# A change to a kernel

A Trainium2 kernel in raw Bass. Each change is traced through the code before it is run; then its result is given, and at the end why.

## The inputs

From the reference program:

~~~python
D_MODEL = 2048
BATCH = 1
SEQ = 256
DEPTH = 2
PLE_DIM = 256
EPS = 1e-6
RW_HEAD_DIM = 64
RW_WIDTH = D_MODEL // 4
RW_HEADS = RW_WIDTH // RW_HEAD_DIM
RW_DECAY_RANK = 32
RW_AAA_RANK = 32
RW_GATE_RANK = 96
RW_LN_EPS = 64e-5
RW_COLS = 3 * RW_WIDTH + RW_DECAY_RANK + RW_AAA_RANK + RW_GATE_RANK
GD_HEAD_DIM = 128
GD_WIDTH = 3 * D_MODEL // 8
GD_HEADS = GD_WIDTH // GD_HEAD_DIM
GD_CONV = 5
GD_CHUNK = 64
GD_COLS = 4 * GD_WIDTH + 4 * GD_HEADS
ML_V_DIM = 128
ML_QK_DIM = 64
ML_WIDTH = D_MODEL - RW_WIDTH - GD_WIDTH
ML_HEADS = ML_WIDTH // ML_V_DIM
ML_CHUNK = 64
ML_GATE_CAP = 15.0
ML_COLS = 2 * ML_HEADS * ML_QK_DIM + 2 * ML_WIDTH + 4 * ML_HEADS
N_IN = RW_COLS + GD_COLS + ML_COLS
D_FF = 11 * D_MODEL // 4
FFN_CONV = 3
kernel_name = "hybrid_rwkv7_gdn_mlstm_encoder"
~~~

The reference program's inputs, by name, type and shape:

~~~text
x: float32 [1, 256, 2048]
p: float32 [2, 1, 256, 256]
norm_mix: float32 [2, 2048]
w_in: float32 [2, 2048, 7120]
rw_shift_mu: float32 [2, 2, 1696]
rw_w0: float32 [2, 2, 512]
rw_w2: float32 [2, 2, 32, 512]
rw_a0: float32 [2, 2, 512]
rw_a2: float32 [2, 2, 32, 512]
rw_g2: float32 [2, 96, 512]
rw_k_k: float32 [2, 512]
rw_k_a: float32 [2, 512]
rw_r_k: float32 [2, 8, 64]
rw_ln_g: float32 [2, 512]
rw_ln_b: float32 [2, 512]
gd_conv_w: float32 [2, 5, 2304]
gd_a_log: float32 [2, 2, 6]
gd_dt_bias: float32 [2, 2, 6]
gd_norm_g: float32 [2, 128]
ml_i_bias: float32 [2, 2, 6]
ml_f_bias: float32 [2, 2, 6]
ml_norm_g: float32 [2, 768]
w_out: float32 [2, 2048, 2048]
norm_ffn: float32 [2, 2048]
w_up: float32 [2, 2048, 11264]
ffn_conv_w: float32 [2, 3, 11264]
ffn_conv_b: float32 [2, 11264]
w_down: float32 [2, 5632, 2048]
norm_ple: float32 [2, 2048]
w_ple_gate: float32 [2, 2048, 2048]
w_ple_proj: float32 [2, 256, 2048]
norm_final: float32 [2048]
~~~

## The kernel

This version passes the check below. Parts that the changes do not touch are left out, as marked.

~~~python
from contextlib import ExitStack
import math
import concourse.bass as bass
from concourse import mybir
from concourse.bass import ds
F32 = mybir.dt.float32
F32R = mybir.dt.float32r
BF16 = mybir.dt.bfloat16
I16 = mybir.dt.int16
ALU = mybir.AluOpType
ACT = mybir.ActivationFunctionType
AX_X = mybir.AxisListType.X
P = 128
# ... lines 14 to 17 left out
def trunk(nc, x, p, norm_mix, w_in, rw_shift_mu, rw_w0, rw_w2, rw_a0, rw_a2, rw_g2, rw_k_k, rw_k_a,
# ... lines 19 to 21 left out
    DEPTH, D, N_IN = w_in.shape
    T = x.shape[1]
    NT = T // P
    KT = D // P
# ... lines 26 to 34 left out
    FF = w_down.shape[1]
    FT = FF // P
    PLE = p.shape[3]
    assert NT == 2 and GP == MP and rw_a2.shape[2] == RD and 2 * RD <= 64 and GH % 2 == 0 and MH % 2 == 0
    RING, KS = 4, 2
    KSLOTS = KT // KS
# ... lines 41 to 54 left out
        if block[0] == "lora":
            return 2 * RD + P
        return sum(block[3]) if block[3] else (GT_W // 2 if block[0] == "gdt" else MT_W // 4)
    NO = D // 512
    NU = FT // 4
    SL_IN = 0
    SL_OUT = SL_IN + KSLOTS * NB
    SL_UP = SL_OUT + KSLOTS * NO
    SL_DOWN = SL_UP + 2 * KSLOTS * NU
# ... lines 64 to 69 stand in the diff
    rows, NR = {}, 0
    for name, n in (("norm0", KT), ("norm1", KT), ("norm2", KT), ("mu", 6 * RC), ("w0", 2 * RC), ("a0", 2 * RC),
                    ("k_k", RC), ("k_a", RC), ("r_k", RC), ("conv", TAPS * 3 * GH), ("fconv", FTAPS * 2 * FT),
                    ("fbias", 2 * FT), ("mu_wa", 2), ("mu_g", 2)):
        rows[name] = NR
        NR += n
    PT = -(-NR // P)
    with ExitStack() as ctx:
        def mono(ap, k=None):
            return ap.rearrange("p a c -> p (a c)")
# ... lines 80 to 89 left out
        H = sb("H", [P, NT, D])
        ring = sb("ring", [P, RING, KS, 512])
        whi = sb("whi", [P, RING, KS, 512], F32R)
        wlo = sb("wlo", [P, RING, KS, 512], F32R)
        u_place = place
        uhi = sb("uhi", [P, KT, T], F32R)
        ulo = sb("ulo", [P, KT, T], F32R)
        UA = at("UA", [P, KT, T], u_place)
        swa = UA[:, :, :].rearrange("p (k c d) t -> p k d c t", k=2, d=2)
        sc1_place = u_place + 4 * KT * T
# ... lines 100 to 114 left out
        small = sb("small", [P, 16])
# ... lines 116 to 119 left out
        pin = mono(heads[:, PT:PT + NT * PLE // P, :]).rearrange("p (t c) -> p t c", t=NT)
# ... lines 121 to 130 left out
        g_bytes = 4 * FT * T
        ghi = at("ghi", [P, FT, T], arena, F32R)
        glo = at("glo", [P, FT, T], arena + g_bytes, F32R)
# ... lines 134 to 136 left out
        TN = [sb(f"TN{d}", [P, 4, P]) for d in range(2)]
        TT = [sb(f"TT{d}", [P, 4, P]) for d in range(2)]
        XS = [sb(f"XS{d}", [P, 4, P]) for d in range(2)]
# ... lines 140 to 145 left out
        YB = sb("YB", [P, NT, D])
        assert arena + 2 * g_bytes <= place - 8 * D + 4 * RW
        projw = YB[:, :, :].rearrange("p k n -> p (k n)").rearrange("p (k n) -> p k n", k=PLE // P)
# ... lines 149 to 159 left out
        w2sb = YB[0:2 * RD, 0, RW:3 * RW].rearrange("p (d c) -> p d c", d=2)
        g2sb = YB[0:RG, 1, RW:2 * RW]
        ew = [YB[:, 1, RW + 3 * T * d:RW + 3 * T * (d + 1)].rearrange("p (k t) -> p k t", k=3) for d in range(2)]
        ch = YB[:, 0, RW:RW + 6 * T].rearrange("p (k t) -> p k t", k=6)
# ... lines 164 to 169 left out
        msq = mono(KB[1][:, :, :]).rearrange("p (k c) -> p k c", c=P)
# ... lines 171 to 174 left out
        pT = XS[0][:, :, :].rearrange("p a c -> p (a c)").rearrange("p (k t) -> p k t", t=T)
        ps = [ctx.enter_context(nc.psum_tensor(f"ps{i}", [P, 512], F32)) for i in range(8)]
        NAMES = """consts masks h_in rows_in mixp_in pin_in proj_in nf_in row_free mixp_free w2_in mln_in
            landed0 landed1 landed2 landed3 hi_ready lo_ready slot_done par_turned par_ready h_ready h_chunk rms_ready rstd_ready u_ready0 u_ready1 ut_psum ut_hi ut_ready
# ... lines 179 to 189 left out
        S = {n: sem(n) for n in NAMES}
# ... lines 191 to 246 left out
        def _(sp):
            for t in range(NT):
                sp.dma_start(H[:, t, :], x[0, t * P:(t + 1) * P, :]).then_inc(S["h_in"], 16)
            with sp.Fori(0, DEPTH) as L:
                base = sp.snap(L * SL)
                def load(slot, src, w, n):
                    sp.wait_ge(S["lo_ready"], n + (slot + 1))
                    sp.dma_start(ring[:, slot % RING, :, 0:w], src).then_inc(S[f"landed{slot % RING}"], 16)
# ... lines 255 to 262 left out
                for i, b in enumerate(blocks):
                    if i == 1:
                        sp.wait_ge(S["ut_ready"], L * 24 + 8)
# ... lines 266 to 281 left out
                sp.wait_ge(S["ut_ready"], L * 24 + 16)
                sp.dma_start(pin, p[L, 0].rearrange("(t q) c -> q t c", q=P)).then_inc(S["pin_in"], 16)
# ... lines 284 to 287 left out
                for i in range(NO):
                    if i == 1:
                        sp.wait_ge(S["ut_ready"], L * 24 + 24)
# ... lines 291 to 293 left out
            sp.wait_ge(S["h_ready"], 3 * DEPTH + 1)
            sp.dma_start(Z[:, 0:D], norm_final.partition_broadcast(P)).then_inc(S["nf_in"], 16)
            for t in range(NT):
                sp.wait_ge(S["fin_out"], t + 1)
                sp.dma_start(out[0, t * P:(t + 1) * P, :], YB[:, t, :]).then_inc(S["out_done"], 16)
            sp.wait_ge(S["out_done"], 16 * NT)
        @block.gpsimd
        def _(pool):
# ... lines 302 to 336 left out
            with pool.Fori(0, DEPTH) as L:
# ... lines 338 to 351 left out
                with pool.Fori(0, NU) as i:
# ... lines 353 to 355 left out
                    pool.tensor_copy(ghi[:, ds(i * 4, 4), :], up_buf(0))
                    pool.drain()
                    pool.tensor_tensor(glo[:, ds(i * 4, 4), :], up_buf(0), ghi[:, ds(i * 4, 4), :].bitcast(F32),
                                       ALU.subtract).then_inc(S["up_done"], 1)
        @block.tensor
        def _(pe):
            pe.sem_inc(S["slot_done"], RING)
            pe.sem_inc(S["lo_ready"], RING)
# ... lines 364 to 368 left out
            def turn(o_, a):
                n = a.shape[0]
                return pe.transpose(o_, a, ident[0:n, 0:n])
            def slot_wait(base, slot):
                pe.wait_ge(S["lo_ready"], base + (RING + slot + 1))
            def product(o_, a, b, first, last):
                mm(o_, a[0], b[0], first, False)
                mm(o_, a[0], b[1], False, False)
                return mm(o_, a[1], b[0], False, last)
            def wparts(slot, kk, lo, n):
                return tuple(w[:, slot % RING, kk, lo:lo + n] for w in (whi, wlo))
            def turn_rows(src, psum_sem):
                for g in range(4):
                    for t in range(NT):
                        if psum_sem == "ut_psum" and g % 2 == 0:
                            pe.wait_ge(S[f"u_ready{t}"], uq + (g // 2 + 1))
                        for c in range(4):
                            last = turn(ps[2 * g + t][:, c * P:(c + 1) * P], src[:, t, (4 * g + c) * P:(4 * g + c + 1) * P])
                        last.then_inc(S[psum_sem], 1)
            def token_product(hi, lo, slot0, base, kt, bank_of, before=None, after=None, at_slot=None):
                for i in range(NO):
                    if before:
                        before(i)
                    for k in range(kt // KS):
                        slot = slot0 + kt // KS * i + k
                        if at_slot:
                            at_slot(i, k)
                        slot_wait(base, slot)
                        for t in range(NT):
                            for kk in range(KS):
                                c = KS * k + kk
                                last = product(ps[bank_of(i, t)][:, :], (hi[:, c, t * P:(t + 1) * P], lo[:, c, t * P:(t + 1) * P]),
                                               wparts(slot, kk, 0, 512), c == 0, c == kt - 1)
                        last.then_inc(S["slot_done"], 1)
                    if after:
                        after(i)
            def rw_prepare(c, n, stage):
                if stage == 0:
                    pe.wait_ge(S["rw_sq"], n + 1)
                    mm(ps[7][:, 0:T], headones[:], ch[:, 2, :], True, True).then_inc(S["rw_ssq"], 1)
                    for t in range(NT):
                        last = turn(ps[3][:, t * P:(t + 1) * P], ch[:, 0, t * P:(t + 1) * P])
# ... lines 411 to 416 left out
            def invert_start(m2, d):
                pe.wait_ge(S["inv_t1"], m2 + (d + 1))
                for j in range(4):
                    last = turn(ps[4 * d + 1][:, j * P:(j + 1) * P], TT[d][:, j, :])
                last.then_inc(S["inv_t1p"], 1)
            def invert(m2, nt, between=None):
# ... lines 423 to 425 left out
                for lv in range(LEV):
                    for d in range(2):
# ... lines 428 to 431 left out
                        for j in range(4):
                            last = mm(ps[4 * d][:, j * P:(j + 1) * P], nt(d, j), TN[d][:, j, :], True, True)
# ... lines 434 to 442 left out
                            last = mm(ps[4 * d + 2][:, j * P:(j + 1) * P], XS[d][:, j, :], TT[d][:, j, :], True, True)
                        last.then_inc(S["inv_t"], 1)
                    if between and lv in between:
                        between[lv]()
            with pe.Fori(0, DEPTH) as L:
                base = pe.snap(L * SL)
                pe.wait_ge(S["h_ready"], L * 3 + 1)
                pe.wait_ge(S["rows_in"], L * ROWS_TOTAL + ROWS_TOTAL)
                for j in range(PT):
# ... lines 452 to 458 stand in the diff
                    if i >= 2:
                        pe.wait_ge(S["blk_evac"], nb + (i - 1))
                    g = 4 * (i % 2)
                    for k in range(KSLOTS):
                        slot = SL_IN + KSLOTS * i + k
                        if i == 0 and k % 2 == 0:
                            pe.wait_ge(S["ut_ready"], L * 24 + max(4, k + 2))
                        slot_wait(base, slot)
                        for c in range(len(tiles or ())):
                            off = 2 * RD * c if kind == "lora" else P * c
                            for kk in range(KS):
                                u = KS * k + kk
                                last = product(ps[g + c][:, 0:T], wparts(slot, kk, off, P), (uhi[:, u, :], ulo[:, u, :]),
                                               u == 0, u == KT - 1)
                        for t in range(0 if tiles else NT):
                            w = width((kind, b, c0, tiles))
                            for kk in range(KS):
                                u = KS * k + kk
                                last = product(ps[g + t][:, 0:w], (uhi[:, u, t * P:(t + 1) * P], ulo[:, u, t * P:(t + 1) * P]),
                                               wparts(slot, kk, 0, w), u == 0, u == KT - 1)
                        last.then_inc(S["slot_done"], 1)
# ... lines 480 to 502 left out
                def rw_pair(c, more):
# ... lines 504 to 517 left out
                    for d in range(2):
# ... lines 519 to 523 left out
                        for j in range(2):
                            last = turn(ps[4 * d + 3][:, T + j * P:T + (j + 1) * P], KB[d][:, j, F * P:(F + 1) * P])
# ... lines 526 to 588 left out
                for j, rowt in enumerate((TN[0], TT[0])):
                    rr = mono(rowt[0:MH, :, :], 4)
# ... lines 591 to 596 left out
                def ml_pair(n, n2, stage):
                    if stage == 1:
                        pe.wait_ge(S["ml_in"], n + 1)
                        for d in range(2):
                            for h in range(2):
                                last = mm(ps[4 * d + 3][:, h * T:(h + 1) * T], small[mh, 8 + h:9 + h].to_broadcast([MH, P]),
# ... lines 603 to 626 left out
                with pe.Fori(0, GP) as i:
# ... lines 628 to 631 left out
                    for j in range(2):
                        last = mm(ps[j][:, :], ones[:], mono(KB[j][:, :, :], 2), True, True)
                    last.then_inc(S["gd_ssq"], 1)
                    for h in range(2):
                        for t in range(NT):
                            last = turn(ps[2][:, (2 * h + t) * P:(2 * h + t + 1) * P], chg[:, h, t * P:(t + 1) * P])
                    last.then_inc(S["gd_vt"], 1)
                    pe.wait_ge(S["gd_qk"], n + 1)
                    for h in range(2):
                        for t in range(NT):
                            last = turn(ps[3][:, (2 * h + t) * P:(2 * h + t + 1) * P], AR[h][:, t, 0, :])
# ... lines 643 to 663 left out
                    for d in range(2):
# ... lines 665 to 667 left out
                        for h in range(2):
                            last = mm(ps[4 * d][:, h * P:(h + 1) * P], TT[d][:, 2 * h + F, :], TN[d][:, 2 * h + F, :], True, True)
# ... lines 670 to 693 left out
                        last.then_inc(S["gd_us"], 1)
                    for d in range(2):
                        B = 1 - FIRST[d]
                        pe.wait_ge(S["gd_usc"], n2 + (d + 1))
                        for h in range(2):
                            j = 2 * h + B
                            last = mm(ps[4 * d + 3][:, j * P:(j + 1) * P], scores[d][:, 3, j, :], KBt[d][:, h, :], True, True)
                        last.then_inc(S["gd_y"], 1)
                pe.wait_ge(S["gd_done"], L * GP + GP)
# ... lines 703 to 709 stand in the diff
                    n = pe.snap(L * NU + i)
                    la = pe.snap(base + i * (2 * KSLOTS))
                    for g in range(2):
                        pe.wait_ge(S["up_vconv" if g else "up_gconv"], n + 1)
                        for k in range(KSLOTS):
                            slot = SL_UP + KSLOTS * g + k
                            slot_wait(la, slot)
                            for c in range(4):
                                for kk in range(KS):
                                    u = KS * k + kk
                                    last = product(ps[4 * g + c][:, 0:T], wparts(slot, kk, c * P, P),
# ... lines 721 to 739 stand in the diff
                def after(i):
                    if i == 0:
                        pe.wait_ge(S["proj_in"], L * 16 + 16)
                    for t in range(NT):
                        for k in range(PLE // P):
# ... lines 745 to 751 stand in the diff
            def a(o_, i_, f, **kw):
                return act.activation(o_, i_, f, **kw)
            def squares(n, i, junk):
                act.drain()
                act.wait_ge(S["h_chunk"], n + (i + 1))
                for t in range(NT):
                    k = NO * t + i
                    if t:
                        act.drain()
                    a(junk, H[:, t, 512 * i:512 * i + 512], ACT.Square, accum_out=ssum[:, k:k + 1])
            def rms(q):
                for t in range(NT):
                    act.drain()
                    a(small[:, 12:12 + NO], ssum[:, NO * t:NO * (t + 1)], ACT.Copy, accum_out=small[:, t:t + 1])
                act.drain()
                return a(small[:, 2:2 + NT], small[:, 0:NT], ACT.Sqrt, scale=1.0 / D, bias=epsb[:, 0:1])\
                    .then_inc(S["rms_ready"], 1)
            def normalise(q):
                act.wait_ge(S["rstd_ready"], q)
                for h in range(2):
                    cols = slice(h * D // 2, (h + 1) * D // 2)
                    a(YB[:, 1, cols], H[:, 1, cols], ACT.Copy, scale=small[:, 5:6]).then_inc(S["u_ready1"], 1)
            def rsqrt(o_, i_, scale, bias):
                a(o_, i_, ACT.Ln, scale=scale, bias=bias)
                act.drain()
                return a(o_, o_, ACT.Exp, scale=-0.5)
            def rw_prepare(n, n2, stage):
                if stage == 0:
# ... lines 780 to 782 left out
                    a(mono(Vt[:, 2:4, :], 2), ps[3][:, 0:T], ACT.Copy).then_inc(S["rw_vtc"], 1)
                if stage in (1, 2):
                    d = stage - 1
                    act.wait_ge(S["rw_cs"], n2 + stage)
                    a(ew[d][:, 0, :], cs[d][:, :], ACT.Exp, scale=-KAPPA)
                    a(ew[d][:, 1, :], cs[d][:, :], ACT.Exp, scale=KAPPA)
                    a(ew[d][:, 2, :], ew[d][:, 2, :], ACT.Exp, scale=-KAPPA)
                    a(mid[d][:, 3:4], mid[d][:, 2:3], ACT.Exp, scale=-KAPPA).then_inc(S["rw_exp"], 1)
            def t1(m2, between=None):
                for d in range(2):
                    act.wait_ge(S["inv_t1p"], m2 + (d + 1))
                    a(mono(TN[d][:, :, :], 4), ps[4 * d + 1][:, :], ACT.Copy).then_inc(S["inv_tn1"], 1)
                ml = act.snap(m2 * LEV)
                for lv in range(LEV):
                    for d in range(2):
                        if lv < LEV - 1:
                            act.wait_ge(S["inv_t"], ml + (2 * lv + d + 1))
                            a(mono(TN[d][:, :, :], 4), ps[4 * d + 1][:, :], ACT.Copy).then_inc(S["inv_tn"], 1)
                    if lv == LEV - 1:
                        act.wait_ge(S["inv_t"], ml + (2 * lv + 2))
                    a(mono(TT[1][:, :, :], 4), ps[6][:, :], ACT.Copy).then_inc(S["inv_tt1"], 1)
                    if between:
                        between(lv)
            def split_hi(base, landed, first, end):
                for slot in range(first, min(end, SL)):
                    w = slot_width(slot)
# ... lines 809 to 816 stand in the diff
                        if row is None:
                            last = a(uhi[:, 4 * g:4 * g + 4, t * P:(t + 1) * P], bank, ACT.Copy)
                        for c in range(4 if row is not None else 0):
                            k = 4 * g + c
                            last = a(uhi[:, k, t * P:(t + 1) * P], bank[:, c, :], ACT.Copy, scale=par[:, row + k:row + k + 1])
                        last.then_inc(S[hi_sem], 1)
            for i in range(NO - 1):
                squares(0, i, mono(XS[1][:, :, :]))
            with act.Fori(0, DEPTH) as L:
                sl = act.snap(L * SL)
                la = act.snap(L * (16 * SL // RING))
                split_hi(sl, la, 0, AHEAD)
                squares(act.snap(L * (3 * NO)), NO - 1, mono(XS[1][:, :, :]))
                rms(L * 3 + 1)
                normalise(L * 3 + 1)
                NSC = sum(b[0] in ("rw", "lora", "gdq") for b in blocks)
                act.wait_ge(S["par_ready"], L + 1)
                turned_hi("ut_psum", "ut_hi", act.snap(L * 24), rows["norm0"])
                def activated(i):
# ... lines 836 to 839 left out
                    if kind == "lora":
                        a(zlora[0:RD, 0, :], zlora[0:RD, 0, :], ACT.Tanh)
                        a(zlora[0:RG, 1, :], zlora[0:RG, 1, :], ACT.Sigmoid).then_inc(S["lora_act"], 1)
# ... lines 843 to 848 left out
                    if kind == "mlt":
                        z = zmt[:, :, max(MW, MT_W // 4 * b):min(2 * MW, MT_W // 4 * (b + 1))]
                        a(z, z, ACT.Sigmoid).then_inc(S["ml_sig"], 1)
                for i, (kind, b, c0, tiles) in enumerate(blocks):
                    end = SL_IN + KSLOTS * (i + 1)
                    split_hi(sl, la, end - KSLOTS + AHEAD, end + AHEAD)
# ... lines 855 to 858 left out
                    act.wait_ge(S["slot_done"], sl + (RING + end))
                    for c, w in enumerate(tiles):
# ... lines 861 to 864 left out
                        else:
                            col = rows["conv"] + TAPS // 2 * 3 * GH + 3 * b + c
                            sc, dst = par[:, col:col + 1], zgd[:, 3 * b + c, :]
                        last = a(dst, ps[4 * (i % 2) + c][0:w, 0:T], ACT.Copy, scale=sc)
                    last.then_inc(S["blk_scaled"], 1)
                for j, nm in enumerate(("w0", "a0")):
                    for c in range(RC):
                        act.wait_ge(S["lora_psum"], L * 8 + (4 * j + c + 1))
                        for d in range(2):
                            col = rows[nm] + RC * d + c
                            last = a(swa[:, j, d, c, :], ps[4 * j + c][:, d * T:(d + 1) * T], ACT.Sigmoid,
# ... lines 876 to 882 left out
                def gate_factors(lv):
                    if lv == 1:
                        act.wait_ge(S["gd_sp"], L + 1)
                        a(gpar[:, 1, :], gpar[:, 1, :], ACT.Exp)
                        a(gx[:, 1, :, :], gx[:, 1, :, :], ACT.Exp, scale=-1.0)
# ... lines 888 to 890 left out
                        a(gy[:, 1, :, :], gy[:, 0, :, :], ACT.Tanh, scale=1.0 / ML_GATE_CAP).then_inc(S["ml_tanh"], 1)
                    if lv == 3:
                        act.wait_ge(S["ml_f"], L + 1)
                        fg = gy[:, 1, :, 2 * MH:4 * MH]
                        a(fg, fg, ACT.Exp, scale=-1.0)
# ... lines 896 to 920 left out
                a(mgates[:, 2, :, :], mgates[:, 1, :, :], ACT.Exp, scale=-1.0).then_inc(S["ml_expm"], 1)
                def ml_pair(n2, lv):
                    if lv == 2:
                        for d in range(2):
                            act.wait_ge(S["ml_arg"], n2 + (d + 1))
                            a(ml_flat(d), ml_flat(d), ACT.Exp, scale=-1.0).then_inc(S["ml_d"], 1)
                with act.Fori(0, GP) as i:
# ... lines 928 to 931 left out
                    for j in range(2):
                        a(mono(ewg[j], 2), ps[j][:, :], ACT.Ln, bias=epsb[:, 0:1])
                    act.drain()
                    for j in range(2):
                        last = a(ewg[j], ewg[j], ACT.Exp, scale=-0.5)
                    last.then_inc(S["gd_rn"], 1)
                    act.wait_ge(S["gd_vt"], n + 1)
                    a(mono(Vt, 4), ps[2][:, :], ACT.Copy).then_inc(S["gd_vtc"], 1)
                    act.wait_ge(S["gd_kt"], n + 1)
                    a(mono(OT, 4), ps[3][:, :], ACT.Copy).then_inc(S["gd_ktc"], 1)
# ... lines 942 to 945 left out
                    for src, dst, lo, done in (("gd_u", ufg, 0, "gd_uf"), ("gd_us", KBt, T, "gd_usc")):
# ... lines 947 to 949 left out
                        for d in range(2):
                            act.wait_ge(S[src], n2 + (d + 1))
                            a(mono(dst[d][:, :, :], 2), ps[4 * d][:, lo:lo + T], ACT.Copy).then_inc(S[done], 1)
                    act.wait_ge(S["gd_ss"], n + 1)
                    rsqrt(st[:, 2, :], st[:, 1, :], 1.0 / P, epsb[:, 0:1]).then_inc(S["gd_rstd"], 1)
                turned_hi("yt_psum", "yt_hi", act.snap(L * 8))
                for i in range(NO):
                    split_hi(sl, la, SL_OUT + KSLOTS * i + AHEAD, SL_OUT + KSLOTS * (i + 1) + AHEAD)
                    squares(act.snap(L * (3 * NO) + NO), i, mono(XS[1][:, :, :]))
                rms(L * 3 + 2)
                normalise(L * 3 + 2)
                turned_hi("ut_psum", "ut_hi", act.snap(L * 24 + 8), rows["norm1"])
                with act.Fori(0, NU) as i:
                    n = act.snap(L * NU + i)
                    sli = act.snap(L * SL + i * (2 * KSLOTS))
                    lai = act.snap(L * (16 * SL // RING) + i * (16 * 2 * KSLOTS // RING))
                    for g in range(2):
                        end = SL_UP + KSLOTS * (g + 1)
                        split_hi(sli, lai, end - KSLOTS + AHEAD, end + AHEAD)
                        if g == 0:
                            act.wait_ge(S["up_done"], n + 1)
                        act.wait_ge(S["slot_done"], sli + (RING + end))
                        for c in range(4):
                            tap = rows["fconv"] + FTAPS // 2 * 2 * FT + FT * g + c
                            bias = rows["fbias"] + FT * g + c
                            last = a(up_buf(g)[:, c, :], ps[4 * g + c][:, 0:T], ACT.Identity, scale=par[:, ds(i * 4 + tap, 1)],
                                     bias=par[:, ds(i * 4 + bias, 1)])
                        last.then_inc(S["up_vact" if g else "up_gact"], 1)
# ... lines 978 to 997 stand in the diff
        @block.vector
        def _(v):
            v.wait_ge(S["consts"], 1)
            v.wait_ge(S["h_in"], 16 * NT)
            v.sem_inc(S["h_ready"], 1)
            v.sem_inc(S["h_chunk"], NO)
            MUL, ADD, SUB, MAX, MIN = ALU.mult, ALU.add, ALU.subtract, ALU.max, ALU.min
            def norm(q):
                v.wait_ge(S["rms_ready"], q)
                v.reciprocal(small[:, 4:4 + NT], small[:, 2:2 + NT]).then_inc(S["rstd_ready"], 1)
                v.drain()
                for h in range(2):
                    cols = slice(h * D // 2, (h + 1) * D // 2)
                    v.tensor_scalar(YB[:, 0, cols], H[:, 0, cols], small[:, 4:5], None, MUL).then_inc(S["u_ready0"], 1)
            def split_lo(base, first, end):
                for slot in range(first, min(end, SL)):
                    w = slot_width(slot)
# ... lines 1015 to 1022 stand in the diff
                        if row is None:
                            last = v.tensor_tensor(ulo[:, 4 * g:4 * g + 4, t * P:(t + 1) * P], bank,
                                                   uhi[:, 4 * g:4 * g + 4, t * P:(t + 1) * P].bitcast(F32), SUB)
                        for c in range(4 if row is not None else 0):
                            k = 4 * g + c
                            last = v.scalar_tensor_tensor(ulo[:, k, t * P:(t + 1) * P], bank[:, c, :], par[:, row + k:row + k + 1],
                                                          uhi[:, k, t * P:(t + 1) * P].bitcast(F32), MUL, SUB)
                        last.then_inc(S[ready_sem], 1)
            def add_taps(groups):
                for k in range(len(groups[0][2])):
                    for psum, z, taps in groups:
                        off, w = taps[k]
                        lo, hi = max(0, -off), T - max(0, off)
                        last = v.scalar_tensor_tensor(z[:, lo:hi], psum[:, lo + off:hi + off], w, z[:, lo:hi], MUL, ADD)
# ... lines 1037 to 1051 stand in the diff
                v.tensor_tensor(TT[d][:, :, :], nt, bmid(lev[1 - d][:, 0, :], 4), MUL).then_inc(S["inv_t1"], 1)
            def invert(m2, between=None):
                ml = v.snap(m2 * LEV)
                for lv in range(LEV):
                    for d in range(2):
                        v.wait_ge(S["inv_x"], ml + (2 * lv + d + 1))
                        v.tensor_tensor(XS[d][:, :, :], third(ps[4 * d][:, :], 4), bmid(lev[d][:, lv + 1, :], 4), MUL)\
                            .then_inc(S["inv_xs"], 1)
                    v.wait_ge(S["inv_t"], ml + (2 * lv + 1))
                    v.tensor_copy(mono(TT[0][:, :, :], 4), ps[2][:, :]).then_inc(S["inv_tt0"], 1)
                    if between:
                        between(lv)
            def head_squares(fam, sq):
# ... lines 1065 to 1067 left out
                v.tensor_reduce(st[:, 1, :], sq, AX_X, ADD).then_inc(S[fam + "_ss"], 1)
            def head_out(i, n, fam, gain, gate, col):
# ... lines 1070 to 1076 left out
                for t in range(NT):
                    last = v.tensor_tensor(YB[:, t, ds(i * T + col, T)].rearrange("p (h c) -> p h c", h=2), o4[:, :, t, :],
                                           gate(t), MUL)
                last.then_inc(S[fam + "_done"], 1)
            with v.Fori(0, DEPTH) as L:
                sl = v.snap(L * SL)
                split_lo(sl, 0, AHEAD)
# ... lines 1084 to 1087 left out
                for dst, m0, m1, k in ((0, rows["mu"], rows["mu"] + 3 * RC, 3 * RC), (3 * RC, rows["mu_wa"], rows["mu_wa"] + 1, 1),
                                       (3 * RC + 1, rows["mu_g"], rows["mu_g"] + 1, 1)):
                    v.tensor_tensor(mu_mid[:, dst:dst + k], par[:, m0:m0 + k], par[:, m1:m1 + k], ADD)
                v.drain()
                v.tensor_scalar(mu_mid[:, :], mu_mid[:, :], -1.0, 1.0, MUL, ADD).then_inc(S["par_ready"], 1)
                norm(L * 3 + 1)
                turned_lo("ut_hi", "ut_ready", v.snap(L * 24), rows["norm0"])
                nsc = 0
                NSC = sum(b[0] in ("rw", "lora", "gdq") for b in blocks)
                for i, (kind, b, c0, tiles) in enumerate(blocks):
                    g = 4 * (i % 2)
                    end = SL_IN + KSLOTS * (i + 1)
                    split_lo(sl, end - KSLOTS + AHEAD, end + AHEAD)
                    if kind in ("rw", "lora", "gdq"):
                        nsc += 1
                        v.wait_ge(S["blk_scaled"], L * NSC + nsc)
                        groups = []
                        for c, w in enumerate(tiles):
                            if kind == "gdq":
                                z = zgd[:, 3 * b + c, :]
                                cols = [(k - TAPS // 2, rows["conv"] + k * 3 * GH + 3 * b + c) for k in range(TAPS) if k != TAPS // 2]
                            elif kind == "rw":
                                z = zrw[:, RC * b + c, :]
                                cols = [(-1, rows["mu"] + RC * b + c), (1, rows["mu1"] + RC * b + c)]
                            else:
                                z = zlora[0:w, c, :]
                                m = rows[("mu_wa", "mu_g")[c]]
                                cols = [(-1, m), (1, m + 1)]
                            groups.append((ps[g + c][0:w, :], z, [(o_, par[0:w, m:m + 1]) for o_, m in cols]))
                        last = add_taps(groups)
                    else:
                        v.wait_ge(S["slot_done"], sl + (RING + end))
# ... lines 1120 to 1134 left out
                def rw_prepare(c, n, stage):
                    r_, k_, v_ = zrw[:, c, :], zrw[:, c + RC, :], zrw[:, c + 2 * RC, :]
                    def pcol(name):
                        return par[:, ds(c + rows[name], 1)]
# ... lines 1139 to 1143 left out
                    if stage in (1, 2):
# ... lines 1145 to 1148 left out
                        for t in range(NT):
# ... lines 1150 to 1152 left out
                            v.tensor_tensor_scan(o_, i_, i_, 0.0, ADD, ALU.bypass)
# ... lines 1154 to 1162 left out
                        v.tensor_tensor(mid[d][:, 2:3], cs[d][:, e:e + 1], mid[d][:, 1 - F:2 - F], ADD)
# ... lines 1164 to 1227 left out
                def rw_pair(c, more):
# ... lines 1229 to 1242 left out
                    for d in range(2):
                        v.wait_ge(S["rw_pv"], n2 + (d + 1))
                        v.tensor_copy(rf[d][:, 0, :], ps[4 * d + 3][:, 0:P])
                        v.tensor_copy(mono(KBt[d][:, :, :], 2), ps[4 * d + 3][:, T:2 * T]).then_inc(S["rw_rf"], 1)
# ... lines 1247 to 1273 left out
                    v.tensor_reduce(st[:, 1, :], q4, AX_X, ADD).then_inc(S["rw_var"], 1)
# ... lines 1275 to 1284 left out
                    v.tensor_tensor(YB[:, :, ds(c * P, P)], tt, sgate[:, :, ds(c * P, P)], MUL).then_inc(S["rw_done"], 1)
# ... lines 1286 to 1313 left out
                v.tensor_tensor(m_r, F_r, M_r, ADD).then_inc(S["ml_rows"], 1)
# ... lines 1315 to 1317 left out
                def ml_pair(i, n, n2, stage):
                    if stage == 0:
# ... lines 1320 to 1324 left out
                        v.tensor_copy(small[0:MH, 8:10], ident[0:MH, ds(i * 2, 2)]).then_inc(S["ml_in"], 1)
# ... lines 1326 to 1341 left out
                    if stage in (4, 5):
# ... lines 1343 to 1354 left out
                        v.reciprocal(st[:, 0, :], st[:, 0, :])
# ... lines 1356 to 1360 left out
                with v.Fori(0, GP) as i:
# ... lines 1362 to 1390 left out
                    for d in range(2):
# ... lines 1392 to 1398 left out
                        v.tensor_tensor(scores[d][:, 2, :, :], scores[d][:, 2, :, :], bmid(ident[:, :], 4), ADD)\
# ... lines 1400 to 1404 left out
                    for d in range(2):
                        F = FIRST[d]
                        v.wait_ge(S["inv_t"], m2 * LEV + (2 * LEV - 1 + d))
                        for h in range(2):
                            for t in range(NT):
                                v.tensor_scalar(TN[d][:, 2 * h + t, :], Vt[:, 2 * h + t, :], gs[:, 20 + 2 * t + d, h:h + 1], None, MUL)
# ... lines 1411 to 1414 left out
                    v.tensor_tensor(OL, OL, msq, ADD)
                    head_squares("ml", msq)
                    for d in range(2):
                        v.wait_ge(S["gd_state"], n2 + (d + 1))
                        v.tensor_copy(mono(S0g[d], 2), ps[4 * d + 1][:, 0:T]).then_inc(S["gd_s0"], 1)
                    for d in range(2):
                        B = 1 - FIRST[d]
                        v.wait_ge(S["gd_ks"], n2 + (d + 1))
                        for h in range(2):
                            v.scalar_tensor_tensor(rf[d][:, h, :], ps[4 * d + 2][:, h * P:(h + 1) * P], gs[:, 4 + 2 * B + d, h:h + 1],
                                                   TN[d][:, 2 * h + B, :], MUL, ADD)
# ... lines 1426 to 1432 left out
                    for d in range(2):
                        v.wait_ge(S["gd_y"], n2 + (d + 1))
                        if d == 0:
                            v.tensor_copy(mono(OL, 4), ps[3][:, :])
                        else:
                            v.tensor_tensor(mono(OL, 4), mono(OL, 4), ps[7][:, :], ADD)
                        v.drain()
                        ob = o4[:, :, 1 - FIRST[d], :]
                        v.tensor_tensor(ob, ob, XS[d][:, 2:4, :], ADD)
# ... lines 1442 to 1446 left out
                turned_lo("yt_hi", "yt_ready", v.snap(L * 8))
                residual(SL_OUT, KT, sl)
                norm(L * 3 + 2)
                turned_lo("ut_hi", "ut_ready", v.snap(L * 24 + 8), rows["norm1"])
                with v.Fori(0, NU) as i:
                    n = v.snap(L * NU + i)
                    sli = v.snap(L * SL + i * (2 * KSLOTS))
                    for g in range(2):
                        end = SL_UP + KSLOTS * (g + 1)
                        split_lo(sli, end - KSLOTS + AHEAD, end + AHEAD)
                        if g == 1:
                            v.wait_ge(S["up_silu"], n + 1)
                        v.wait_ge(S["up_vact" if g else "up_gact"], n + 1)
                        groups = []
                        for c in range(4):
                            taps = [(k - FTAPS // 2, par[:, ds(i * 4 + (rows["fconv"] + k * 2 * FT + FT * g + c), 1)])
                                    for k in range(FTAPS) if k != FTAPS // 2]
# ... lines 1464 to 1475 stand in the diff
                    v.wait_ge(S["ple_sig"], L * NO + (i + 1))
                    v.wait_ge(S["ple_psum"], L * NO + (i + 1))
                    for t in range(NT):
                        s_ = mono(TN[t][:, :, :], 4)
                        v.tensor_tensor(s_, s_, ps[4 * (i % 2) + 2 + t][:, :], MUL)
                    v.drain()
                    for t in range(NT):
                        hh = H[:, t, 512 * i:512 * i + 512]
                        last = v.tensor_tensor(hh, hh, mono(TN[t][:, :, :], 4), ADD)
                    last.then_inc(S["h_chunk"], 1)
                v.drain().then_inc(S["h_ready"], 1)
            v.wait_ge(S["rms_ready"], 3 * DEPTH + 1)
            v.reciprocal(small[:, 4:4 + NT], small[:, 2:2 + NT])
            v.wait_ge(S["nf_in"], 16)
            v.drain()
            for t in range(NT):
                v.scalar_tensor_tensor(YB[:, t, :], H[:, t, :], small[:, 4 + t:5 + t], Z[:, 0:D], MUL, MUL).then_inc(S["fin_out"], 1)
# ... lines 1493 to 1512 left out
~~~

## The check

Each version is built for the chip and then run in the instruction-level simulator with its race detector on. The run must end, and the outputs must be finite and agree with the reference within bounds. A version can fail by a data race, a semaphore race, a deadlock, NaN or inf, wrong values, a read of memory that it has not written, or a refusal by the build. The simulator fills memory that was never written with NaN and refuses most reads of bytes that still belong to an earlier tile.

## Change 1, to the kernel above

~~~diff
--- before.py
+++ after.py
@@ -64,6 +64,7 @@
     SL_PLE = SL_DOWN + NO * FT // KS
     SL = SL_PLE + KSLOTS * NO
     AHEAD = RING - 1
+    TURN_SLOT = 3
     def slot_width(slot):
         return width(blocks[slot // KSLOTS]) if slot < SL_OUT else 512
     assert SL % RING == 0 and all(s % RING == 0 for s in (SL_OUT, SL_UP, SL_DOWN, SL_PLE, 2 * KSLOTS))
@@ -452,7 +453,7 @@
                     last = turn(ps[j // 4][:, (j % 4) * P:(j % 4 + 1) * P], prow[:, j, :])
                 last.then_inc(S["par_turned"], 1)
                 pe.wait_ge(S["par_ready"], L + 1)
-                uq = pe.snap(L * 6)
+                uq = pe.snap(L * 4)
                 turn_rows(YB, "ut_psum")
                 nb = pe.snap(L * NB)
                 for i, (kind, b, c0, tiles) in enumerate(blocks):
@@ -703,7 +704,7 @@
                 turn_rows(YB, "yt_psum")
                 pe.wait_ge(S["yt_ready"], L * 8 + 8)
                 token_product(uhi, ulo, SL_OUT, base, KT, lambda i, t: 2 * i + t)
-                uq = pe.snap(L * 6 + 2)
+                uq = pe.snap(L * 4 + 2)
                 turn_rows(YB, "ut_psum")
                 with pe.Fori(0, NU) as i:
                     pe.wait_ge(S["ut_ready"], L * 24 + 16)
@@ -721,19 +722,29 @@
                                                    (uhi[:, u, :], ulo[:, u, :]), u == 0, u == KT - 1)
                             last.then_inc(S["slot_done"], 1)
                 pe.wait_ge(S["up_gconv"], L * NU + (NU + 1))
-                def last_channels(i, k):
+                def turn_chunk(g):
+                    pe.wait_ge(S["h_chunk"], L * (3 * NO) + (2 * NO + g + 1))
+                    for t in range(NT):
+                        for c in range(4):
+                            last = turn(ps[2 * g + t][:, c * P:(c + 1) * P], H[:, t, (4 * g + c) * P:(4 * g + c + 1) * P])
+                        last.then_inc(S["ut_psum"], 1)
+                def between_slots(i, k):
                     if i == 0 and k == (FT - 4) // KS:
                         pe.wait_ge(S["up_done"], L * NU + (NU + 1))
-                token_product(ghi, glo, SL_DOWN, base, FT, lambda i, t: 2 * i + t, at_slot=last_channels)
-                uq = pe.snap(L * 6 + 4)
-                turn_rows(YB, "ut_psum")
-                pe.wait_ge(S["ut_ready"], L * 24 + 24)
-                pe.wait_ge(S["pin_in"], L * 16 + 16)
-                for k in range(PLE // P):
-                    for t in range(NT):
-                        last = turn(ps[7][:, (2 * k + t) * P:(2 * k + t + 1) * P], pin[:, t, k * P:(k + 1) * P])
-                last.then_inc(S["p_turned"], 1)
-                pe.wait_ge(S["pt_ready"], L + 1)
+                        pe.wait_ge(S["pin_in"], L * 16 + 16)
+                        for kk in range(PLE // P):
+                            for t in range(NT):
+                                last = turn(ps[7][:, (2 * kk + t) * P:(2 * kk + t + 1) * P], pin[:, t, kk * P:(kk + 1) * P])
+                        last.then_inc(S["p_turned"], 1)
+                    if i == NO - 1 and k == 0:
+                        pe.wait_ge(S["pt_ready"], L + 1)
+                    if i > 0 and k == TURN_SLOT:
+                        turn_chunk(i - 1)
+                token_product(ghi, glo, SL_DOWN, base, FT, lambda i, t: 2 * i + t, at_slot=between_slots)
+                turn_chunk(NO - 1)
+                def channels(i, k):
+                    if i == 0 and k % 2 == 0:
+                        pe.wait_ge(S["ut_ready"], L * 24 + (16 + max(4, k + 2)))
                 def before(i):
                     if i >= 2:
                         pe.wait_ge(S["h_chunk"], L * (3 * NO) + (3 * NO + i - 1))
@@ -745,7 +756,7 @@
                             last = mm(ps[4 * (i % 2) + 2 + t][:, :], pT[:, k, t * P:(t + 1) * P],
                                       projw[:, k, 512 * i:512 * i + 512], k == 0, k == PLE // P - 1)
                     last.then_inc(S["ple_psum"], 1)
-                token_product(uhi, ulo, SL_PLE, base, KT, lambda i, t: 4 * (i % 2) + t, before, after)
+                token_product(uhi, ulo, SL_PLE, base, KT, lambda i, t: 4 * (i % 2) + t, before, after, channels)
         @block.scalar
         def _(act):
             act.wait_ge(S["consts"], 1)
@@ -809,8 +820,8 @@
                     act.wait_ge(S[f"landed{slot % RING}"], landed + 16 * (slot // RING + 1))
                     act.wait_ge(S["slot_done"], base + (slot + 1))
                     a(whi[:, slot % RING, :, 0:w], ring[:, slot % RING, :, 0:w], ACT.Copy).then_inc(S["hi_ready"], 1)
-            def turned_hi(psum_sem, hi_sem, q8, row=None):
-                for g in range(4):
+            def turned_hi(psum_sem, hi_sem, q8, row=None, groups=range(4)):
+                for g in groups:
                     for t in range(NT):
                         act.wait_ge(S[psum_sem], q8 + (2 * g + t + 1))
                         bank = third(ps[2 * g + t][:, :], 4)
@@ -978,20 +989,27 @@
                         if g == 0:
                             act.wait_ge(S["up_gconv"], n + 2)
                             a(up_buf(0), up_buf(0), ACT.Silu).then_inc(S["up_silu"], 1)
+                hq, uq = act.snap(L * (3 * NO) + 2 * NO), act.snap(L * 24 + 16)
                 for i in range(NO):
-                    split_hi(sl, la, SL_DOWN + FT // KS * i + AHEAD, SL_DOWN + FT // KS * (i + 1) + AHEAD)
-                    squares(act.snap(L * (3 * NO) + 2 * NO), i, YB[:, 1, 0:512])
+                    first = SL_DOWN + FT // KS * i + AHEAD
+                    split_hi(sl, la, first, first + TURN_SLOT)
+                    if i:
+                        squares(hq, i - 1, YB[:, 1, 0:512])
+                        turned_hi("ut_psum", "ut_hi", uq, rows["norm2"], (i - 1,))
+                    split_hi(sl, la, first + TURN_SLOT, first + FT // KS)
+                turned_hi("ut_psum", "ut_hi", uq, rows["norm2"], (NO - 1,))
+                squares(hq, NO - 1, YB[:, 1, 0:512])
                 rms(L * 3 + 3)
-                normalise(L * 3 + 3)
-                turned_hi("ut_psum", "ut_hi", act.snap(L * 24 + 16), rows["norm2"])
                 for i in range(NO):
                     end = SL_PLE + KSLOTS * (i + 1)
                     split_hi(sl, la, end - KSLOTS + AHEAD, end + AHEAD)
                     if i:
                         squares(act.snap(L * (3 * NO) + 3 * NO), i - 1, mono(XS[1][:, :, :]))
+                    else:
+                        act.wait_ge(S["rstd_ready"], L * 3 + 3)
                     act.wait_ge(S["slot_done"], sl + (RING + end))
                     for t in range(NT):
-                        last = a(mono(TN[t][:, :, :], 4), ps[4 * (i % 2) + t][:, :], ACT.Sigmoid)
+                        last = a(mono(TN[t][:, :, :], 4), ps[4 * (i % 2) + t][:, :], ACT.Sigmoid, scale=small[:, 4 + t:5 + t])
                     last.then_inc(S["ple_sig"], 1)
             squares(3 * NO * DEPTH, NO - 1, mono(XS[1][:, :, :]))
             rms(3 * DEPTH + 1)
@@ -1015,8 +1033,8 @@
                     v.wait_ge(S["hi_ready"], base + (slot + 1))
                     v.tensor_tensor(wlo[:, slot % RING, :, 0:w], ring[:, slot % RING, :, 0:w],
                                     whi[:, slot % RING, :, 0:w].bitcast(F32), SUB).then_inc(S["lo_ready"], 1)
-            def turned_lo(hi_sem, ready_sem, q8, row=None):
-                for g in range(4):
+            def turned_lo(hi_sem, ready_sem, q8, row=None, groups=range(4)):
+                for g in groups:
                     for t in range(NT):
                         v.wait_ge(S[hi_sem], q8 + (2 * g + t + 1))
                         bank = third(ps[2 * g + t][:, :], 4)
@@ -1037,15 +1055,17 @@
                     if k < len(groups[0][2]) - 1:
                         v.drain()
                 return last
+            def add_residual(i, end, sl):
+                v.wait_ge(S["slot_done"], sl + (RING + end))
+                for t in range(NT):
+                    hh = H[:, t, 512 * i:512 * i + 512]
+                    last = v.tensor_tensor(hh, hh, ps[2 * i + t][:, :], ADD)
+                last.then_inc(S["h_chunk"], 1)
             def residual(slot0, kt, sl):
                 for i in range(NO):
                     end = slot0 + kt // KS * (i + 1)
                     split_lo(sl, end - kt // KS + AHEAD, end + AHEAD)
-                    v.wait_ge(S["slot_done"], sl + (RING + end))
-                    for t in range(NT):
-                        hh = H[:, t, 512 * i:512 * i + 512]
-                        last = v.tensor_tensor(hh, hh, ps[2 * i + t][:, :], ADD)
-                    last.then_inc(S["h_chunk"], 1)
+                    add_residual(i, end, sl)
                 v.drain().then_inc(S["h_ready"], 1)
             def invert_start(d, nt):
                 v.drain()
@@ -1464,12 +1484,21 @@
                             groups.append((ps[4 * g + c], up_buf(g)[:, c, :], taps))
                         last = add_taps(groups)
                         last.then_inc(S["up_vconv" if g else "up_gconv"], 1)
-                residual(SL_DOWN, FT, sl)
-                norm(L * 3 + 3)
-                turned_lo("ut_hi", "ut_ready", v.snap(L * 24 + 16), rows["norm2"])
-                v.wait_ge(S["p_turned"], L + 1)
-                v.tensor_copy(pT[:, :, :].rearrange("p k t -> p (k t)"), ps[7][:, :])
-                v.drain().then_inc(S["pt_ready"], 1)
+                uq = v.snap(L * 24 + 16)
+                for i in range(NO):
+                    first = SL_DOWN + FT // KS * i + AHEAD
+                    split_lo(sl, first, first + TURN_SLOT)
+                    if i:
+                        turned_lo("ut_hi", "ut_ready", uq, rows["norm2"], (i - 1,))
+                    if i == 1:
+                        v.wait_ge(S["p_turned"], L + 1)
+                        v.tensor_copy(pT[:, :, :].rearrange("p k t -> p (k t)"), ps[7][:, :]).then_inc(S["pt_ready"], 1)
+                    split_lo(sl, first + TURN_SLOT, first + FT // KS)
+                    add_residual(i, SL_DOWN + FT // KS * (i + 1), sl)
+                v.drain().then_inc(S["h_ready"], 1)
+                turned_lo("ut_hi", "ut_ready", uq, rows["norm2"], (NO - 1,))
+                v.wait_ge(S["rms_ready"], L * 3 + 3)
+                v.reciprocal(small[:, 4:4 + NT], small[:, 2:2 + NT]).then_inc(S["rstd_ready"], 1)
                 for i in range(NO):
                     end = SL_PLE + KSLOTS * (i + 1)
                     split_lo(sl, end - KSLOTS + AHEAD, end + AHEAD)
~~~

### Trace

1. The diff, hunk by hunk.
 - `TURN_SLOT = 3` is a new constant.
 - PE: `uq` goes from `L * 6` to `L * 4` (`u_ready0`, `u_ready1`), then `L * 4 + 2`.
 - PE down phase: `turn_chunk(g)` transposes H chunk g into banks 2g and 2g+1 (waits `h_chunk`, increments `ut_psum`). `between_slots` moves the pin transposes into ps[7] to trip (0, 20), waits `pt_ready` at (3, 0), and calls `turn_chunk(i - 1)` at k = 3. `channels` gates the PLE product on `ut_ready`.
 - ACT: `turned_hi` gains `groups`; the down loop interleaves it; `normalise` goes; the PLE sigmoid takes `scale=small[:, 4 + t:5 + t]`.
 - DVE: `turned_lo` gains `groups`; `add_residual` is split out; the down loop interleaves it; the pT copy moves to i == 1; `norm` becomes a bare reciprocal.

2. Sizes. NO = 4, KT = 16, KSLOTS = 8, FT = 44, FT // KS = 22, NU = 11, RING = 4, AHEAD = 3. The down phase has 88 slots. `ghi` and `glo` hold 4·44·256 = 45056 bytes per partition each.

3. `u_ready` counts. `norm` and `normalise` each increment twice per call and are now called twice per layer, so 4 per layer. `turn_rows` waits uq + 1 and uq + 2 with uq = 4L and 4L + 2. The counts agree, and `turn_chunk` does not wait on `u_ready`.

4. `h_chunk`. The start gives 4 and the out residual 4 more, so 8 at the start of down in layer 0. `turn_chunk(0)` waits 9, which `add_residual(0)` gives; `turn_chunk(3)` waits 12. `squares(hq, i - 1)` at i = 1 waits 8 + 1 = 9. `before(2)` waits 12 + 1 = 13, the first PLE chunk. These agree. `h_ready`, `rms_ready` and `rstd_ready` keep three increments per layer.

5. Can the interleave deadlock? Number the down slots from 0. Before `add_residual(0)`, DVE has split slots through 24. PE runs 22, 23 and 24, then at k = 3 waits for `h_chunk`, which needs only slots 0 to 21 done. DVE and ACT at i = 1 first split 25 to 27, whose `slot_done` waits need slots 21 to 23, already issued before the turn. ACT then waits `ut_psum`, PE supplies it, and DVE follows on `ut_hi`. Slot 28 needs slot 24, done before the turn. Trips i = 2 and 3 shift by 22. In the tail, `turn_chunk(3)` needs `add_residual(3)`, which follows splits through slot 90; no cycle appears. `p_turned` is raised at (0, 20), before DVE's wait at i = 1.

6. Banks. `turn_chunk(g)` overwrites banks 2g and 2g+1 only after DVE's add has read them. The product of trip i uses banks 2i and 2i+1, a different pair. ps[7] receives pin at (0, 20) after `up_done`, and trip 3 writes banks 6 and 7 after `pt_ready`, so pin is read first. Pool's wait before the `up_done` work (lines 353 to 355) is left out. PLE trip 0 writes banks 0 and 1 after `ut_ready` 16 + 4 (groups 0 and 1 read), and banks 2 and 3 in `after`, when `ut_ready` is 24. k = 4 waits 22 for channels 8 to 11 and k = 6 waits 24. No bank conflict shows.

7. uhi and ulo are rewritten from trip i = 1. Their last reader was the up product, earlier on PE than the transposes that raise `ut_psum`. `ghi` and `glo` were filled while uhi was being read by the up product in the passing code, so those do not share bytes.

8. Junk against projw. ACT now runs `squares(hq, 3, YB[:, 1, 0:512])` after `turned_hi` of group 3, while SP waits `ut_ready` 24 at PLE i == 1; lines 291 to 293 are left out and seem to load projw, which is all of YB. Does that load overtake the junk write? By the order of the load helper, loads for PLE trip 0 come first. The eighth needs lo of slot SL_PLE + 3, which DVE splits after `v.wait_ge(S["rms_ready"], L * 3 + 3)`. `rms` drains after the squares. If trip 0's loads precede the projw load, the path is ordered.

9. Arithmetic. The turned rows are H times the norm2 gain without the per-token rstd. The product rows are tokens, so the sigmoid's `[P,1]` scale restores it; ACT waits `rstd_ready` 3L + 3 first. The value is the same.

10. pT. Its bytes are `pT = XS[0][:, :, :]`, 2048 bytes per partition. The copy formerly came after the whole down product. Now it comes at i == 1, with PE still to read every channel of `ghi` and `glo` in trips 1, 2 and 3. Do XS[0] and those buffers share bytes? `ghi` is put at `arena` and `glo` at `arena + g_bytes` by `at`, not `sb`. TN, TT, XS and YB then come from `sb`, and the layout is bounded by `assert arena + 2 * g_bytes <= place - 8 * D + 4 * RW`. YB is 2·2048·4 = 16384 = 8·D bytes, so the right side is YB's start plus 2048 bytes: the pair may run over what precedes YB and even into `YB[:, 0, 0:RW]`. The definition of `arena` is left out, so the overlap is not shown by one line.

11. A second sign of the overlap. Every `squares` outside the down phase uses `mono(XS[1][:, :, :])` as junk: at the start, in the out phase and in PLE. Only down uses `YB[:, 1, 0:512]`. That is what a layout requires in which XS lies inside `ghi` or `glo` while they are live. A rough sum agrees: the z buffers come to about 56 KiB, `scores0` to 8 KiB and TN plus TT to 8 KiB, so XS would begin near 72 KiB from `arena`, inside the 88 KiB.

12. If so, is the write ordered against PE? DVE waits `ut_hi` and `p_turned`, which place it after trip 0 and after the turn at (1, 3). PE then issues slots 25 to 27 with no wait on pT, and waits `pt_ready` only at (3, 0). So `v.tensor_copy(pT...)` and the trip-1 matmuls reading that part of `ghi` or `glo` are unordered, and the later trips read pin data as activations. The Trainium skill's architecture overview calls unsynced concurrent access to the same memory by independent engines a real hazard.

13. Weighing. Counts, banks, ring and scaling close. The pT copy into XS[0] while the down operands are live is the one access that the printed layout lines speak against; the unseen `arena` line leaves doubt. The race would be met in layer 0 at trip i = 1, before any wrong output is compared. The forecast is a data race between the DVE write of pT and PE reads of `ghi`/`glo`.

Verdict before the run: it fails with a data race (chance of passing: 30 in 100).

### Result

The version read memory that it had not written, or went out of bounds.

~~~text
RuntimeError: Attempt to read data for sbuf tensor glo_88 (id: 45) accessed memory that's potentially conflicting with
  - XS0_96 (line 85, 
~~~

## Trying a fix

Steps 10 to 12 found it: the cut message's `XS0_96` holds `pT`, and `glo_88` is the operand that the down product still reads. The pin copy needs bytes outside both operands until the last down slot; row 1 of `YB` lies beyond the printed bound.

~~~diff
--- before.py
+++ after.py
@@ -1493,7 +1493,8 @@
                     if i == 1:
                         v.wait_ge(S["p_turned"], L + 1)
-                        v.tensor_copy(pT[:, :, :].rearrange("p k t -> p (k t)"), ps[7][:, :]).then_inc(S["pt_ready"], 1)
+                        v.tensor_copy(YB[:, 1, 512:1024], ps[7][:, :]).then_inc(S["pt_ready"], 1)
                     split_lo(sl, first + TURN_SLOT, first + FT // KS)
                     add_residual(i, SL_DOWN + FT // KS * (i + 1), sl)
+                v.tensor_copy(pT[:, :, :].rearrange("p k t -> p (k t)"), YB[:, 1, 512:1024])
                 v.drain().then_inc(S["h_ready"], 1)
                 turned_lo("ut_hi", "ut_ready", uq, rows["norm2"], (NO - 1,))
~~~

`pt_ready` still frees `ps[7]` before trip 3. The copy into `pT` follows the last `slot_done` wait, so `glo` is dead. The drain and group 3's `ut_ready` put it before PE's `after(0)` and before the `projw` load. The 512 floats miss the junk in `YB[:, 1, 0:512]`. The remaining risk is a left-out user of those `YB` columns, or a second fault hidden until now; neither looks likely. Chance of passing: 82 in 100.

The patched version passed the check.

The run confirms that staging the pin data in `YB[:, 1, 512:1024]` cures the fault; the patched version was not run on a chip. The early pin transposes and the interleave stay; the price is a second copy into `pT` after the last `add_residual`. `pin`'s own bytes, read out once `p_turned` is raised, look like another place, though the lines of `heads` are left out. Two points of the patch rest on left-out lines: that the `projw` load stands after SP's wait for `ut_ready` 24, and that nothing loads `g2sb`, a printed view of the same columns `YB[0:RG, 1, RW:2 * RW]`, during the down phase. The passing run tests them only as a whole.

## Why change 1 failed

The rule is the checker's: most reads of bytes that belong to another tensor are refused, and this matmul's read of `glo` is one. That the two share bytes comes from the message. Every down trip reads all 44 channels of both operands, so later matmuls are bound to meet the overwritten bytes.

Before the change the copy came only after `residual(SL_DOWN, FT, sl)`, whose last `slot_done` wait covers every down read.

A chip would be harmed, by the code: PE waits `pt_ready` before trip 3, so that trip certainly multiplies transposed pin data in place of low parts of `glo`. Not run there.

The trace in hindsight. Steps 10 to 12 reached the cause; step 13 chose the wrong outcome: "The forecast is a data race". Step 12 said PE's trip-1 reads and the copy are "unordered" without checking `lo_ready`. DVE makes the copy before `split_lo(sl, first + TURN_SLOT, ...)`, so PE's wait for slot 28 puts it and all later slots after the copy. Only slots 25 to 27 can race, and they read channels 6 to 11.

Step 11's rough 72 KiB from `arena` lies about 28 KiB into `glo`; at 1024 bytes a channel that is near channel 28, read first in trip 1 at about slot 36, which is ordered. On that estimate there is no race, only a later read of overwritten bytes. Even without the estimate, `pe.wait_ge(S["pt_ready"], L + 1)` at trip 3 makes the bad read certain, and a certain fault ranks above a possible one.

To carry over. When a write moves earlier into a loop that still reads an overlapping buffer, find which later reads of the shared bytes the existing semaphores order after the write: unless the buffer is filled again in between, those are certain reads of another tensor's bytes, and only the reads left unordered can be a race.
